# A change to a kernel

A Trainium2 kernel in Tile. Each change is traced through the code before it is run; then its result is given, and at the end why.

## The inputs

From the reference program:

~~~python
D_MODEL = 1024
BATCH = 1
SEQ = 2048
DEPTH = 1
DEC_BATCH = 8
DEC_SEQ = 1
PAST_LEN = 512
PAGE_SIZE = 128
HEAD_DIM_A = 64
N_HEADS_A = 6
D_A = N_HEADS_A * HEAD_DIM_A
D_B = D_MODEL - D_A
N_HEADS_B = 4
HEAD_DIM_B = D_B // N_HEADS_B
DILATED_BRANCHES = ((128, 1), (512, 4), (2048, 16))
WINDOW_MAX = 2048
N_BUCKETS = 32
REL_MAX_DIST = 2048
CONV_W = 4
MLSTM_CHUNK = 128
D_FF = 4 * D_MODEL
N_GATES = 2 * N_HEADS_B
D_IN = 3 * D_A + 2 * D_B + N_GATES
SPLITS = [D_A, 2 * D_A, 3 * D_A, 3 * D_A + D_B, 3 * D_A + 2 * D_B]
EPS = 1e-6
NEG = -1e30
kernel_name = "hybrid_dilated_attn_mlstm_decode_step"
_first_inputs = setup_inputs
_narrow_inputs = setup_inputs
~~~

The reference program's inputs, by name, type and shape:

~~~text
x_prompt: float32 [1, 2048, 1024]
x_sample: float32 [8, 1, 1024]
cache_win_k: float32 [1, 8, 512, 6, 64]
cache_win_v: float32 [1, 8, 512, 6, 64]
state_conv: float32 [1, 8, 3, 640]
state_C: float32 [1, 8, 4, 160, 160]
state_n: float32 [1, 8, 4, 160]
state_m: float32 [1, 8, 4]
rel_bias: float32 [32, 6]
norm1_g: float32 [1, 1024]
w_in: float32 [1, 1024, 2440]
gate_bias: float32 [1, 8]
conv_w: float32 [1, 4, 640]
conv_b: float32 [1, 640]
wq_head: float32 [1, 4, 160, 160]
wk_head: float32 [1, 4, 160, 160]
attn_out_g: float32 [1, 384]
mh_norm_g: float32 [1, 640]
skip: float32 [1, 640]
w_out: float32 [1, 1024, 1024]
norm2_g: float32 [1, 1024]
w_ff1: float32 [1, 1024, 4096]
w_ff2: float32 [1, 4096, 1024]
final_g: float32 [1024]
~~~

## The kernel

This version passes the check below. Parts that the changes do not touch are left out, as marked.

~~~python
import math
from contextlib import ExitStack
import numpy as np
import concourse.bass as bass
import concourse.tile as tile
from concourse import mybir
from concourse.masks import make_identity
F32 = mybir.dt.float32
F32R = mybir.dt.float32r
BF16 = mybir.dt.bfloat16
AF = mybir.ActivationFunctionType
OP = mybir.AluOpType
AX = mybir.AxisListType
P = 128
D = 1024
S = 2048
NB = 8
T = S + NB
KD = 8
NT = 16
DA = 384
DB = 640
H = 4
E = 160
HA = 6
HD = 64
# ... lines 27 to 30 left out
VW = HA * (HD + 1)
# ... lines 32 to 52 left out
def body(tc, I, O):
    nc = tc.nc
    pinned = [False]
    class Pin:
        def __init__(self, eng):
            self.eng = eng
# ... lines 59 to 72 left out
    def pool(es, name, bufs=1, side="left", space=None):
        kw = dict(space=space) if space is not None else dict(side=side)
        return es.enter_context(tc.tile_pool(name=name, bufs=bufs, reuse_waits="tile", **kw))
    es = scope()
    consts = pool(es, "consts")
    small = pool(es, "small", 3)
    dram = es.enter_context(tc.tile_pool(name="dram", bufs=1, space=bass.MemoryType.DRAM))
# ... lines 80 to 83 left out
    q_d = [dram.tile([DA, S], F32, name=f"q{x}_d") for x in "hl"]
    k_d = [dram.tile([DA, S], F32, name=f"k{x}_d") for x in "hl"]
    v_d = dram.tile([HA, S, HD + 1], F32, name="v_d")
    xbT_d = dram.tile([DB, S], F32, name="xbT_d")
    cT_d = dram.tile([DB, S], F32, name="cT_d")
    G1_d = dram.tile([DB, S], F32, name="G1_d")
    G2_d = dram.tile([DB, S], F32, name="G2_d")
    oB_d = dram.tile([DB, S], F32, name="oB_d")
    R_d = [dram.tile([S, RW], F32, name=f"R{b}_d") for b in range(3)]
# ... lines 93 to 95 left out
    tr_d = dram.tile([3, P, HA * 384], F32, name="tr_d")
    qs_d = dram.tile([NB, DA], F32, name="qs_d")
    ks_d = dram.tile([NB, DA], F32, name="ks_d")
    vs_d = dram.tile([NB, VW], F32, name="vs_d")
    x2_d = dram.tile([T, D], F32, name="x2_d")
    h2_d = [dram.tile([D, n], F32, name=f"h2{i}_d") for i, n in enumerate((1024, 1032))]
# ... lines 102 to 106 left out
    osT = [consts.tile([P, KD, NB], F32R, name=f"osT{i}") for i in range(2)]
# ... lines 108 to 112 left out
    mprev = consts.tile([P, NT + 1, H], F32, name="mprev")
    mbig = consts.tile([P, P], F32, name="mbig")
    pcol = consts.tile([P, 5, 31], F32, name="pcol")
# ... lines 116 to 121 stand in the diff
        return rsqrt(v, n, 1)
    def rsqrt(v, n, w):
        l = small.tile([P, w], F32, name=f"rs_l{w}")
        act.activation(l[:n], v[:n], AF.Ln)
        y = small.tile([P, w], F32, name=f"rs_y{w}")
        act.activation(y[:n], l[:n], AF.Exp, scale=-0.5)
        a = small.tile([P, w], F32, name=f"rs_a{w}")
# ... lines 129 to 134 left out
        o = small.tile([P, w], F32, name=f"rs_o{w}")
        vec.tensor_tensor(o[:n], y[:n], a[:n], op=OP.mult)
        return o
    def split(hi, lo, src, eng=None):
        last_hi[0] = act.activation(hi, src, AF.Copy)
        last_lo[0] = (eng or vec).tensor_tensor(lo, src, hi.bitcast(F32), op=OP.subtract)
# ... lines 141 to 144 left out
    def norm_x(jk, xt, n, g):
        ss = small.tile([P, 1], F32, name="ss")
        act.activation(jk[:n], xt[:n], AF.Square, accum_out=ss[:n])
        r = rms_rstd(ss[:n], n, D)
        vec.scalar_tensor_tensor(xt[:n], xt[:n], r[:n], g[:n], op0=OP.mult, op1=OP.mult)
    def move_x(psp, xt, n, pieces):
        for i in range(2):
            pt = psp.tile([P, 4, P], F32, name="ptp", tag="t")
            for k in range(4):
                pe.transpose(pt[:, k, :n], xt[:n, (4 * i + k) * P:(4 * i + k + 1) * P], ident[:n, :n])
            for hi, lo, c0, a, b in pieces:
                kk = slice(4 * i, 4 * i + 4)
                split(hi[:, kk, c0:c0 + b - a], lo[:, kk, c0:c0 + b - a], pt[:, :, a:b])
    def wm_prep(pool, psp, MT, wq_n, wk_n):
        wT = {}
        for name, nat in (("wq_head", wq_n), ("wk_head", wk_n)):
            w = I[name][0]
# ... lines 162 to 231 left out
    def setup_gates(wp, ps):
# ... lines 233 to 254 left out
        pt = ps.tile([W, P], F32, name="ptp", tag="t")
# ... lines 256 to 260 left out
        pt = ps.tile([P, W], F32, name="ptp", tag="t")
# ... lines 262 to 264 left out
        pt = ps.tile([P, W], F32, name="ptp", tag="t")
        pe.matmul(pt, sel, fl(cmT), start=True, stop=True)
# ... lines 267 to 281 left out
        act.activation(emt, emt, AF.Exp, scale=-1.0)
# ... lines 283 to 288 left out
        for src, dst in ((Mt, MtT_d), (ws, wsT_d)):
            pt = ps.tile([W, P], F32, name="ptp", tag="t")
            pe.transpose(pt, fl(src), ident)
            sT = wp.tile([W, P], F32, name="sT", bufs=2)
            vec.tensor_copy(sT, pt)
            nc.sync.dma_start(dst, sT)
        nc.sync.dma_start(O["p_m"][0], mprev[0:1, NT])
    def logsig(wp, out, f, n, shape):
        ab = wp.tile(shape, F32, name="ls_ab")
        vec.scalar_tensor_tensor(ab[:n], f, -1.0, f, op0=OP.mult, op1=OP.max)
        act.activation(ab[:n], ab[:n], AF.Exp, scale=-1.0)
        act.activation(ab[:n], ab[:n], AF.Ln, bias=1.0)
        vec.scalar_tensor_tensor(out[:n], f, 0.0, ab[:n], op0=OP.min, op1=OP.subtract)
    def merge(wk, Rs, n, ga):
        M = HD + 1
        mn = wk.tile([P, HA, 1], F32, name="mn")
        vec.tensor_tensor(mn, Rs[0][:, :, M:], Rs[1][:, :, M:], op=OP.min)
        vec.tensor_tensor(mn, mn, Rs[2][:, :, M:], op=OP.min)
        d = wk.tile([P, 3, HA, 1], F32, name="dw")
# ... lines 308 to 310 left out
        sh = [P, HA, M]
# ... lines 312 to 317 left out
        rd = wk.tile([P, HA, 1], F32, name="rd")
        vec.reciprocal(rd, acc[:, :, HD:])
        o = wk.tile([P, DA], F32, name="o", bufs=1)
        ov = o.rearrange("p (h e) -> p h e", e=HD)
        vec.tensor_tensor(ov, acc[:, :, :HD], rd.to_broadcast([P, HA, HD]), op=OP.mult)
        ss = small.tile([P, 1], F32, name="ss")
        act.activation(Rs[1][:, :, :HD], ov, AF.Square, accum_out=ss)
# ... lines 325 to 330 stand in the diff
        yield
        pT = wk.tile([P, H, 256], F32, name="ppT")
        for h0 in (0, 2):
# ... lines 334 to 339 left out
            for i in range(2):
                act.activation(pT[:, h0 + i], pq[i], AF.Copy)
# ... lines 342 to 347 left out
        for h in range(H):
            rs = slice(32 * h, 32 * h + 32)
            act.activation(pz[rs, h], pq[rs], AF.Copy)
        yield cp, pT, pz
    def chunk(wk, ps, c, pair, St, v1):
# ... lines 353 to 355 left out
        ts = slice(t0, t0 + P)
        xb = wk.tile([P, 5, P], F32, name="xbc")
# ... lines 358 to 364 stand in the diff
                          MtT_d[H * c:H * c + H].rearrange("h t -> (h t)").partition_broadcast(P))
        gp.tensor_tensor(Mb, Mb, mbig[:, None, :].to_broadcast([P, H, P]), op=OP.add)
        Em = wk.tile([P, H, P], F32, name="Em")
# ... lines 368 to 374 stand in the diff
        psA = ps.tile([P, H, P], F32, name="psA", tag="s", bufs=2)
        for h in range(H):
# ... lines 377 to 381 left out
        for src, dst, kind in ((xb, v1, 0), (cp, None, 1)):
            pt = ps.tile([P, 4, P], F32, name="pt", tag="t")
            for j in range(4):
                pe.transpose(pt[:, j], src[:, j] if kind == 0 else src[:, j, cs], ident)
            p4 = ps.tile([P, P], F32, name="pt", tag="t")
            pe.transpose(p4, src[:, 4] if kind == 0 else src[:, 4, cs], ident)
            p4v = p4.rearrange("p (h e) -> p h e", e=32)
            if kind == 0:
                act.activation(v1[:, :, 0:P], pt, AF.Copy)
                act.activation(v1[:, :, P:E], p4v, AF.Copy)
# ... lines 392 to 396 left out
        if c:
            wb = wk.tile([P, H, P], F32, name="wb", bufs=1)
            gp.tensor_tensor(wb, wr, pT[:, :, cs], op=OP.mult)
            wz = wk.tile([P, H, P], F32, name="wz", bufs=1)
            gp.tensor_tensor(wz, wr, pz[:, :, cs], op=OP.mult)
# ... lines 402 to 412 left out
        for j, uu, dd in parts:
            if c:
                vec.scalar_tensor_tensor(Sn[:, j], So[:, j], dd, uu, op0=OP.mult, op1=OP.add)
# ... lines 416 to 418 left out
        ss = wk.tile([P, H], F32, name="hss")
        den = wk.tile([P, H], F32, name="hden")
        jk = wk.tile([P, E], BF16, name="hjk", bufs=1)
        nus = wk.tile([P, H, E + 1], F32, name="nus", bufs=1)
        for i in range(2):
# ... lines 424 to 430 left out
            act.activation(nus[:, 2 * i:2 * i + 2], nu, AF.Copy)
        vec.tensor_tensor(den, nus[:, :, E], emt[:, c], op=OP.max)
        vec.scalar_tensor_tensor(den, nus[:, :, E], -1.0, den, op0=OP.mult, op1=OP.max)
        for h in range(H):
            act.activation(jk, nus[:, h, :E], AF.Square, accum_out=ss[:, h:h + 1])
# ... lines 436 to 438 left out
        vec.tensor_tensor(ss, ss, rd, op=OP.mult)
        vec.tensor_tensor(ss, ss, rd, op=OP.mult)
        vec.tensor_scalar(ss, ss, 1.0 / E, EPS, op0=OP.mult, op1=OP.add)
        r = rsqrt(ss, P, H)
# ... lines 443 to 449 left out
        pt = ps.tile([P, 4, P], F32, name="pt", tag="t")
        for j in range(4):
            pe.transpose(pt[:, j], hb[:, j], ident)
        p4 = ps.tile([P, P], F32, name="pt", tag="t")
        pe.transpose(p4, hb[:, 4], ident)
# ... lines 455 to 461 stand in the diff
            for v0, v1_, tag in ((0, P, "n"), (P, E + 1, "n")):
                n = v1_ - v0
                pc = ps.tile([P, E], F32, name="pc", tag="n", bufs=2)
                pe.matmul(pc[:n], S_[:, h, v0:v1_], wk_n[:, h], start=True, stop=False)
                pe.matmul(pc[:n], S_[rs, 4, v0:v1_], wk_n[rs, 4], start=False, stop=True)
                cb = wk.tile([P, E], F32, name="cb")
                act.activation(cb[:n], pc[:n], AF.Copy, scale=ISE)
                m = min(n, E - v0)
                nc.sync.dma_start(O["p_C"][0, 0, h, v0:v0 + m], cb[:m])
                if n > m:
                    nc.sync.dma_start(O["p_n"][0, 0, h:h + 1], cb[m:m + 1])
    def sample_attn(ps, psm):
        sA = scope()
        sp = pool(sA, "spa", 2, "right")
        nb48 = sp.tile([48, 3, 384], F32, name="nb48", bufs=1)
        nc.sync.dma_start(nb48, tb_d.rearrange("b h y -> h b y"))
        kc = I["cache_win_k"][0].rearrange("b t h e -> b t (h e)")
        vc = I["cache_win_v"][0].rearrange("b t h e -> b t (h e)")
        W0 = 512
        sc = [sp.tile([P, NB, HA], F32, name=f"sc{i}", bufs=1) for i in range(2)]
        def loads(b, src, new):
            x = sp.tile([P, DA], F32, name="kx", bufs=4)
            nc.sync.dma_start(x, src[b, W0 - P:])
            y = sp.tile([97, DA], F32, name="ky", bufs=4)
            nc.sync.dma_start(y[1:97], src[b, 0:W0 - P:4])
            if new is ks_d:
                nc.sync.dma_start(y[0:1], ks_d[b:b + 1])
            else:
                nc.sync.dma_start(y[0:1].rearrange("p (h e) -> p h e", e=HD),
                                    vs_d[b:b + 1].rearrange("p (h e) -> p h e", e=HD + 1)[:, :, :HD])
            return x, y
        def k_loads(b):
            qb = sp.tile([P, DA], F32, name="qbr", tag="qbr")
            nc.sync.dma_start(qb, qs_d[b].partition_broadcast(P))
            return loads(b, kc, ks_d), qb
        nxt = k_loads(0)
        pend = []
        def reduce_k():
            for i, b, t_, n in pend.pop(0):
                vec.tensor_reduce(sc[i][:n, b], t_[:n].rearrange("p (h e) -> p h e", e=HD), axis=AX.X, op=OP.add)
# ... lines 502 to 517 left out
        pt = ps.tile([48, 225], F32, name="pt", tag="t")
# ... lines 519 to 537 left out
        pt = ps.tile([P, 2, 48], F32, name="pt", tag="t")
# ... lines 539 to 555 left out
        for i in range(2):
            hs = slice(HD * i, HD * i + HD)
            vec.tensor_copy(oT[hs], po[hs, :, i::2].rearrange("p b j -> p j b"))
        yield
        pt = ps.tile([NB, 3, P], F32, name="pt", tag="t")
# ... lines 561 to 563 left out
        ss = sp.tile([NB, 1], F32, name="sss", bufs=1)
        jk = sp.tile([NB, DA], BF16, name="sjk", bufs=1)
        act.activation(jk, acc, AF.Square, accum_out=ss)
# ... lines 567 to 570 left out
        pt = ps.tile([P, 3, NB], F32, name="pt", tag="t")
# ... lines 572 to 576 left out
    def cache_copies():
        for src, dst in (("cache_win_k", "s_k"), ("cache_win_v", "s_v")):
            sv = I[src][0].rearrange("b t h e -> b t (h e)")
            ov = O[dst][0].rearrange("b t h e -> b t (h e)")
            for b in range(NB):
                for r in range(0, 512, 128):
                    r1 = min(r + 128, 511)
# ... lines 584 to 589 left out
    def sample_mlstm(ps, wq_n, wk_n):
# ... lines 591 to 597 left out
        for wn, dd, scl in ((wq_n, qm_d, 1.0), (wk_n, km_d, ISE)):
# ... lines 599 to 607 left out
        pt = ps.tile([NB, 4, P], F32, name="pt", tag="t")
        for j in range(4):
            pe.transpose(pt[:, j], xb_s[:, j], ident)
        p4 = ps.tile([NB, 4, 32], F32, name="pt", tag="t")
# ... lines 612 to 645 left out
        jk = sp.tile([P, E], F32, name="jkm", tag="tm")
        dt_ = sp.tile([P, 4], F32, name="dotm", bufs=1)
        vec.tensor_tensor(jk, qP, kP, op=OP.mult)
        vec.tensor_reduce(dt_[:, 0:1], jk, axis=AX.X, op=OP.add)
        vec.tensor_tensor(jk, qP, nP, op=OP.mult)
# ... lines 651 to 706 left out
        pt = ps.tile([P, 5, NB], F32, name="pt", tag="t")
        for j in range(5):
            pe.transpose(pt[:, j], hp[:, j], ident[:NB, :NB])
        ob = sp.tile([P, 5, NB], F32, name="obs", bufs=1)
        vec.tensor_tensor(ob, G2_s, pt, op=OP.mult)
# ... lines 712 to 715 left out
    BLK = [(0, 344), (344, 340), (684, 340), (1024, 344), (1368, 344), (1712, 344)]
# ... lines 717 to 724 left out
    def norm_and_v():
# ... lines 726 to 729 left out
        g1 = p1.tile([P, D], F32, name="g1", bufs=1)
        gb = p1.tile([P, 8], F32, name="gb", bufs=1)
        vts = [p1.tile([P, HA, HD + 1], F32, name=f"vt{i}", bufs=1) for i in range(2)]
        xts = [p1.tile([P, D], F32, name="xt", bufs=3) for _ in range(3)]
        jks = [p1.tile([P, D], BF16, name=f"jk{i}", bufs=1) for i in range(2)]
# ... lines 735 to 738 left out
        def load_x(t):
            xt = xts[t]
            nc.sync.dma_start(xt, I["x_prompt"][0, t * P:(t + 1) * P, :])
# ... lines 742 to 748 left out
        nc.scalar.dma_start(g1, I["norm1_g"][0].partition_broadcast(P))
# ... lines 750 to 755 left out
        nc.scalar.dma_start(gb, I["gate_bias"][0].partition_broadcast(P))
        for vt in vts:
            gp.memset(vt[:, :, HD:], 1.0)
        for r0, src in ((0, I["state_conv"][0].rearrange("b i c -> (b i) c")), (24, I["conv_w"][0]),
                        (28, I["conv_b"]), (29, I["skip"]), (30, I["mh_norm_g"])):
            n = src.shape[0]
            sv = src.rearrange("r (h c) -> r h c", c=E)
            nc.gpsimd.dma_start(prow[r0:r0 + n, :4 * P].rearrange("r (h c) -> r h c", c=P), sv[:, :, :P])
            nc.gpsimd.dma_start(prow[r0:r0 + n, 4 * P:].rearrange("r (h c) -> r h c", c=32), sv[:, :, P:])
        def get_x(t):
# ... lines 766 to 768 left out
            xt = p1.tile([P, D], F32, name="xt", bufs=3)
            nc.sync.dma_start(xt[:n], I["x_prompt"][0, t * P:t * P + P, :] if t < NT else I["x_sample"][:, 0, :])
            return xt
        def norm(t):
            if t > NT:
                return None
            xt = get_x(t)
            norm_x(jks[t % 2], xt, P if t < NT else NB, g1)
            return xt
        def where(t):
            return (P if t < NT else NB,) + tuple(XT[min(t // 8, 1)]) + (t * P - 1024 * min(t // 8, 1),)
# ... lines 780 to 785 stand in the diff
        move(0, first)
        split_wv(1)
# ... lines 788 to 790 left out
        sraw.close()
        for t in range(NT + 1):
            n, xh, xl, cc = where(t)
            c0 = t * P
# ... lines 795 to 800 left out
                move(t + 1, ahead)
                ahead = norm(t + 2)
# ... lines 803 to 816 stand in the diff
        vec.tensor_copy(pcol, pp)
        for cols, f in (((24, 29), 0.5), ((29, 31), 0.5)):
            vec.tensor_scalar(pcol[:, :, cols[0]:cols[1]], pcol[:, :, cols[0]:cols[1]], f, None, op0=OP.mult)
        s1.close()
# ... lines 821 to 825 left out
    def load_w(col, rem=False, q=nc.sync, pl=None):
        n = 3 if pl is None else 1
        pl = pl or wp
        wh = pl.tile([P, KD, P], F32R, name="wh", bufs=n)
        wl = pl.tile([P, KD, P], F32R, name="wl", bufs=n)
        raw = pl.tile([P, KD, P], F32, name="wraw")
# ... lines 832 to 840 left out
    wp = pool(swp, "wp", 2, "right")
    def proj(psp, tag, wh, wl, bi):
        b0, n = BLK[bi]
        b0 -= 1024 * (bi // 3)
        xh, xl = XT[bi // 3]
        ps = psp.tile([P, 512], F32, name="pmm", tag=tag, bufs=4 if tag == "mm" else 2)
        for k in range(KD):
            mm3(ps[:, :n], wh[:, k], wl[:, k], xh[:, k, b0:b0 + n], xl[:, k, b0:b0 + n], k == 0, k == KD - 1)
        return ps
    def project_qk():
        s1 = scope()
        ev = pool(s1, "evq", 2, "right")
        def to_rows(which, j, bi, qb):
            b0, n = BLK[bi]
            last = bi == 5
            m = n - NB if last else n
            if which == "k":
# ... lines 858 to 861 left out
                    pe.transpose(pt[:wi, i], qb[:, i * P:i * P + wi], ident)
                kt = ev.tile([P, 3, P], F32, name="kt")
# ... lines 864 to 885 stand in the diff
                    m = n - NB if last else n
                    hi = ev.tile([P, 344], F32R, name="qhi")
                    lo = ev.tile([P, 344], F32R, name="qlo")
                    if which == "k":
                        qb = ev.tile([P, 344], F32, name="qb", bufs=3)
                        act.activation(qb[:, :n], ps[:, :n], AF.Copy)
                        split(hi[:, :n], lo[:, :n], qb[:, :n])
                    else:
                        act.activation(hi[:, :n], ps[:, :n], AF.Copy, scale=-0.125)
                        vec.scalar_tensor_tensor(lo[:, :n], ps[:, :n], -0.125, hi[:, :n].bitcast(F32),
                                                 op0=OP.mult, op1=OP.subtract)
                        if last:
# ... lines 898 to 904 stand in the diff
                    sw0.close()
                    setup_bias(pool(sset, "setb", 1, "right"), pst)
                if which == "k" and j == 1:
                    sset.close()
# ... lines 909 to 919 stand in the diff
            xw = load_w(base, rem)
            ow = load_w(base + DB, rem)
# ... lines 922 to 925 left out
            for bi in range(3 * sb, 3 * sb + 3):
                b0, n = BLK[bi]
# ... lines 928 to 938 stand in the diff
                    vec.scalar_tensor_tensor(c[:, :m], xb[:, i:i + m], wc[i], c[:, :m], op0=OP.mult, op1=OP.add)
                if last:
# ... lines 941 to 944 left out
                    vec.scalar_tensor_tensor(c[:, m:n], xb[:, 3 + m:3 + n], wc[3], c[:, m:n], op0=OP.mult, op1=OP.add)
                    vec.tensor_copy(xb_s[:, j], xb[:, 3 + m:3 + n])
                    pt = pst.tile([P, P], F32, name="ptp", tag="t")
                    pe.transpose(pt[:11], xb[:, n - 8:n + 3], ident)
                    xr = ev.tile([11, P], F32, name="xr")
# ... lines 950 to 963 stand in the diff
                g1 = ev.tile([P, 344], F32, name="g1t")
# ... lines 965 to 977 stand in the diff
            hs = slice(HD * h, HD * h + HD)
            nb = wk.tile([P, 640], F32, name="nb")
            for b, (o, w) in enumerate(NBW):
                load_bias(nb[:, o:o + w], b, h)
            Q, KH, KL = (wk.tile([P, S], F32, name=x) for x in ("Q2", "KH", "KL"))
            for dst, lo, hi in ((Q, q_d[0], q_d[1]), (KH, k_d[0], k_d[0]), (KL, k_d[1], k_d[1])):
                nc.sync.dma_start(dst[:HD], lo[hs])
                nc.sync.dma_start(dst[HD:], hi[hs])
            return nb, Q.bitcast(F32R), KH.bitcast(F32R), KL.bitcast(F32R)
        def rows(t, b, g, rs, off, w):
            st = ((rs, P * rs), (4 * rs, rs), (16 * rs, rs))[b]
            row = (512 * g, 512 * g, 4 * g)[b]
            return bass.AP(tensor=t.tensor, offset=t.offset + row * rs + off, ap=[[st[0], P], [st[1], 4], [1, w]])
        def front(hd, b, tiles):
# ... lines 992 to 996 left out
            for e, (a, w, mn, vts) in enumerate(tiles):
                for i, K in enumerate((KH, KL)):
                    if w == 256:
                        mv, out, c0 = K[:, a - P * d:a + (P - 1) * d + 1:d], s_[:, e], 0
                    elif b == 0:
                        mv, out, c0 = K[:, 0:256], s_[:, e], 0
                    else:
                        mv = K.rearrange("p (z x r) -> p z r x", x=P, r=d)[:, a // (P * d), (a - e) % d:(a - e) % d + 2]
                        out, c0 = s_[:, e].rearrange("p (r x) -> p r x", r=2), e * P
                    pe.matmul(out, Q[:, a:a + (P - 1) * d + 1:d], mv, start=i == 0, stop=i == 1)
                sm = wk.tile([P, 256], F32, name="sm", bufs=3)
                vec.tensor_tensor_reduce(sm[:, :w], s_[:, e, c0:c0 + w], nb[:, o + bw - w:o + bw], 1.0, 3e38,
                                         OP.add, OP.min, mn)
                act.activation(ex[:, e, :w], sm[:, :w], AF.Exp, bias=mn, scale=-1.0)
            return ex
        def turn(tiles, ex):
            nks = [t[1] // P for t in tiles]
            pt = ps.tile([P, 2, 2, P], F32, name="pt", tag="t")
# ... lines 1015 to 1021 left out
                for e, nk in enumerate(nks):
                    vec.tensor_copy(pT[:, e, :nk], pt[:, e, :nk])
# ... lines 1024 to 1029 stand in the diff
                nk = w // P
                for kb in range(nk):
# ... lines 1032 to 1040 stand in the diff
            if pend:
                tiles, ex, *rest = pend.pop(0)
                turned.append((tiles, turn(tiles, ex), *rest))
        for h in range(HA):
            cur = hd
            for b in (2, 1, 0):
                vprev = None
# ... lines 1048 to 1056 stand in the diff
                        for t in (i, i + 1):
                            a = (512 * g + P * t, 512 * g + t, 4 * g + t)[b]
                            prev = None
                            if b == 0:
                                prev = V[:, t - 1] if t else (vprev[:, 3] if g else None)
                            elif b == 1 and g:
                                prev = vprev[:, t]
                            tiles.append((a, P if prev is None else 256, R4[:, t, HD + 1:],
                                          [V[:, t]] if prev is None else [prev, V[:, t]]))
                        ex = front(cur, b, tiles)
                        if len(pend) == DEPTH:
                            flush()
                        pend.append((tiles, ex, i, R4, dst))
                        yield
# ... lines 1071 to 1076 stand in the diff
        for _ in range(0 if i<1 else 1 if i<4 else 2):
            next(sa_, None)
    for _ in sa_:
        pass
    sx0.close()
    spA.close()
# ... lines 1083 to 1089 left out
    sev.close()
    swp.close()
    sx1.close()
    def mlstm(wk):
# ... lines 1094 to 1097 left out
        for _ in wm_prep(pool(s1, "wm", 1, "right"), ps, MT, wq_n, wk_n):
            yield
        s1.close()
# ... lines 1101 to 1108 left out
        for c in range(NT):
            if c % 2 == 0:
                for pair in mk_pair(wk, ps, c * P, MT, pzs[(c // 2) % 2]):
                    yield
# ... lines 1113 to 1118 stand in the diff
                if i % 2:
                    next(sg, None)
                yield
# ... lines 1122 to 1127 stand in the diff
        yield
    with tc.issue_after(last_tanh[0].ins):
        act.preload_act_table_set(LNEXP)
    s1 = scope()
    def load_wout():
        wo = I["w_out"][0]
# ... lines 1134 to 1148 left out
    mls = pool(sml, "mls", 2, "right")
# ... lines 1150 to 1158 left out
    sat.close()
    pw = pool(s1, "pw", 1, "left")
    woh = pw.tile([P, KD, D], F32R, name="woh")
    wol = pw.tile([P, KD, D], F32R, name="wol")
    pod = pool(s1, "pod", 2, "left")
    def part_m(t):
# ... lines 1165 to 1167 left out
        nc.sync.dma_start(od, cm_(oB_d)[:, :, t * P:(t + 1) * P])
# ... lines 1169 to 1188 left out
        pt = psp.tile([P, 3, P], F32, name="ptp", tag="t")
# ... lines 1190 to 1194 left out
    def project_out(t, om, oa, xs, pos, mid):
# ... lines 1196 to 1198 left out
        for i, x_ in enumerate(xs):
            ds = slice(w * i, w * i + w)
            nc.sync.dma_start(x_[:n], I["x_prompt"][0, t0:t0 + P, ds] if t < NT else I["x_sample"][:, 0, ds])
        for ks, ops in (((3, 4, 5, 6, 7), om), ((0, 1, 2), oa)):
# ... lines 1203 to 1206 left out
            if ops is om:
# ... lines 1208 to 1211 left out
        for i, x_ in enumerate(xs):
            nc.sync.dma_start(x2_d[t0:t0 + n, w * i:w * i + w], x_[:n])
    def fetch(pl, t, n_=None):
        n = P if t < NT else NB
        xt = pl.tile([P, D], F32, name="xt2", bufs=n_)
        nc.sync.dma_start(xt[:n], x2_d[t * P:t * P + n])
        return xt
# ... lines 1219 to 1221 left out
    praw = pool(sraw, "praw", 3, "right")
    wo_gen = load_wout()
    o = None
    for _ in ml_:
        for _ in range(NW):
            next(wo_gen, None)
        if o is None:
# ... lines 1229 to 1231 left out
    sraw.close()
# ... lines 1233 to 1239 left out
    sml.close()
    spB.close()
# ... lines 1242 to 1247 left out
    ORDER = {1: (5, 1, 2, 3, 6, 4, 7), 2: (5, 3, 1, 2, 6, 4, 7)}
    SB = ((0, 512, 1), (1024, 516, 2))
    def phase_c(om, o):
# ... lines 1251 to 1269 stand in the diff
            hd = h2_d[sb].rearrange("(i k p) t -> i p k t", i=2, p=P)
            for i in range(2):
                pt = pst.tile([P, 4, P], F32, name="ptp", tag="t")
# ... lines 1273 to 1279 stand in the diff
        for sb in range(2):
            for c in range(2):
                for ph in (1, 2):
                    for p in ORDER[ph]:
# ... lines 1284 to 1286 left out
                        for j in range(2 if ph == 1 else 4):
                            bunits.append(dict(sb=sb, c=c, ph=ph, p=p, j=j))
                        for ds in dsets:
                            for f0 in range(0, 8, nf):
# ... lines 1291 to 1294 left out
                                steps.append(dict(sb=sb, c=c, ph=ph, p=p, ds=ds, fs=range(f0, f0 + nf), b0=base,
# ... lines 1296 to 1298 left out
        for j, u_ in enumerate(bunits):
            lag = 3 - u_["j"] if u_["ph"] == 1 else 2
            u_["es"] = max(u_["first"] - lag, bunits[j - 4]["last"] + 1 if j >= 4 else -9, bunits[j - 1].get("es", -9) if j else -9)
            u_["ss"] = u_["es"] - 1
            u_["ls"] = u_["ss"] - 1
# ... lines 1304 to 1306 left out
        nb_ = dict(ls=0, ss=0, es=0)
        gpp, spq = Pin(nc.gpsimd), Pin(nc.sync)
        late_sq = []
        def kept(d):
# ... lines 1311 to 1314 left out
            f0, c0 = P * d["fs"][0], P * d["ds"][0]
            return sum_d[d["c"], d["p"]][f0:f0 + P * nf, c0:c0 + P * nd].rearrange("(i p) d -> p i d", p=P)
        def a_load(s):
# ... lines 1318 to 1320 left out
            if d["sb"] and kept(d) is not None:
# ... lines 1322 to 1325 left out
            for (r, q), name in zip([x for x in blocks[:2] if x], ("ax", "ay")):
                x = wst.tile([P, 4 * 256], F32, name=name, bufs=3 if name == "ax" else 2)
                if d["ph"] == 1:
                    f0 = 2048 * d["c"] + 1024 * r + P * d["fs"][0]
                    src = w1[512 * q:512 * q + 512, f0:f0 + 256].rearrange("(k p) f -> p k f", p=P)
                    spq.dma_start(x.rearrange("p (k f) -> p k f", k=4), src)
                else:
                    nf, nd = len(d["fs"]), len(d["ds"])
                    f0 = 2048 * d["c"] + 1024 * q + P * d["fs"][0]
                    c0 = 512 * r + P * d["ds"][0]
                    src = w2[f0:f0 + P * nf, c0:c0 + P * nd].rearrange("(i p) d -> p i d", p=P)
# ... lines 1337 to 1358 left out
        def b_load(j):
# ... lines 1360 to 1366 left out
            for (kh, th), name in zip(blocks, names):
                nb = 2 if name == "bx" else 1
                x = wst.tile([P, 2, 516], F32, name=name, bufs=nb)[:, :, :W]
                r0 = 512 * kh + 256 * u_["j"]
# ... lines 1371 to 1409 left out
        def put(dst, src, sign, new, nb):
            if nb > 1:
                dst = dst.rearrange("p (n w) -> p n w", n=nb)
            if new:
                act.activation(dst, src, AF.Copy, scale=float(sign))
            else:
                vec.tensor_tensor(dst, dst, src, op=OP.add if sign > 0 else OP.subtract)
# ... lines 1417 to 1421 left out
        def run_step(s, pool_, acc):
# ... lines 1423 to 1435 left out
            if ph == 1:
                av = [a.rearrange("p (k f) -> p k f", k=4) for a in (ah, al)]
                bu = [bunits[d["b0"] + j]["x"] for j in range(2)]
                for i, f in enumerate(d["fs"]):
# ... lines 1440 to 1443 left out
                    for blk, sign in PROD_C[p]:
# ... lines 1445 to 1449 left out
                        put(cv, pf, sign, new, nb)
                        if (blk, p) in (((0, 1), 3), ((1, 0), 4), ((1, 1), 6), ((0, 0), 7)):
                            done.append(cv)
                    square()
                    late_sq.extend(done)
            else:
                av = [a.rearrange("p (i d) -> p i d", i=nf) for a in (ah, al)]
                for dl, dp in enumerate(d["ds"]):
# ... lines 1458 to 1461 left out
                    for i, f in enumerate(d["fs"]):
                        bh, bl = bunits[d["b0"] + f // 2]["x"]
                        bh, bl = bh[:, f % 2], bl[:, f % 2]
                        for x_, y_, a, b in ((av[0], bh, f == 0, False), (av[0], bl, False, False), (av[1], bh, False, f == 7)):
                            for n in range(nb):
                                pe.matmul(pf[:, n, :w], x_[:, i, dsl], y_[:, n * w:n * w + w], start=a, stop=b)
                    if d["fs"][-1] == 7:
                        pv = pf[:, :, :w] if nb > 1 else pf[:, 0, :w]
                        for blk, sign in PROD_C[p]:
                            new = (blk, dp) not in first
                            first[blk, dp] = True
                            put(acc[:, 4 * blk[0] + dp, blk[1] * W:blk[1] * W + W], pv, sign, new, nb)
        def half(xt, acc, base, t, i):
# ... lines 1475 to 1478 left out
            xv = xt[:n, 512 * i:512 * i + 512]
            vec.tensor_tensor(xv, xv, pt[:n].rearrange("p k d -> p (k d)"), op=OP.add)
        def final(xt, t):
            t0, n = t * P, P if t < NT else NB
            jk = stg.tile([P, D], BF16, name="jkc", bufs=1)
            ss = small.tile([P, 1], F32, name="ss")
            act.activation(jk[:n], xt[:n], AF.Square, accum_out=ss[:n])
            r = rms_rstd(ss[:n], n, D)
            vec.scalar_tensor_tensor(xt[:n], xt[:n], r[:n], fg[:n], op0=OP.mult, op1=OP.mult)
            nc.sync.dma_start(O["y_prompt"][0, t0:t0 + n] if t < NT else O["y_sample"][:, 0], xt[:n])
        moving = None
        for t in range(1, NT + 1):
            n = P if t < NT else NB
# ... lines 1492 to 1509 stand in the diff
                ahead(t - 17)
# ... lines 1511 to 1517 stand in the diff
        copies = cache_copies()
        NE = 5
        sq3 = pc.tile([P, 3, NE], F32, name="sq3")
        bg, ready = [], []
        acc = None
        for s, d in enumerate(steps):
# ... lines 1524 to 1526 left out
            if new_phase:
                if ph == 1:
                    first.clear()
                if sb == 1 and c == 0 and ph == 1:
                    sps.close()
                    psf = pool(st, "psg", 3, space=PSUM)
                if ph == 2 and c == 0:
                    first.clear()
                    acc = ap_.tile([P, KD, 1032], F32, name="acc")
# ... lines 1536 to 1549 left out
            for _ in range(3 if sb and c and ph == 2 else 1):
                if bg and (c or s % 3 == 0):
                    bg.pop(0)()
            if ph == 2:
                next(copies, None)
            if d["end"] and ph == 2 and c == 1:
                late, early = range(13, NT + 1), range(8, 13)
                if p == 7 and not sb or p == 6 and sb:
                    held = {}
                    def job(t, stop, acc=acc, base=base, held=held):
                        if t - 1 in held:
                            x_ = held.pop(t - 1)
# ... lines 1562 to 1568 left out
                elif p == 4 and sb:
                    xts = {}
                    def add(t, ks, acc=acc, base=base):
                        x_, t0, n = xts[t], t * P, len(ks)
# ... lines 1573 to 1577 left out
                        jk = stg.tile([P, D], BF16, name="jkc", bufs=1)
                        act.activation(jk[:, :P * n], xv, AF.Square, accum_out=sq3[:, n - 2 if n > 2 else ks[0] // 2, t - 8:t - 7])
                    def start(t, add=add):
                        k = t - 8
                        x_ = rp.tile([P, 2, 516], F32, name=f"R01{k}" if k < 4 else "R000")
# ... lines 1583 to 1591 left out
                elif p == 7 and sb:
# ... lines 1593 to 1604 left out
                    for t in early:
                        x_, k = xts[t], t - 8
# ... lines 1607 to 1623 left out
def kernel(**inputs):
# ... lines 1625 to 1627 left out
    arrays, I, O = {}, {}, {}
    for name in _INS + ["oh"]:
        a = np.ascontiguousarray(bucket_onehot() if name == "oh" else inputs[name])
        arrays[f"in_{name}_dram"] = a
        I[name] = nc.dram_tensor(f"in_{name}_dram", a.shape, mybir.dt.from_np(a.dtype), kind="ExternalInput").ap()
    for i, (name, shape) in enumerate(_OUTS):
        O[name] = nc.dram_tensor(f"out_{i}_dram", shape, F32, kind="ExternalOutput").ap()
# ... lines 1635 to 1638 left out
~~~

## The check

Each version is built for the chip and then run in the instruction-level simulator with its race detector on. The run must end, and the outputs must be finite and agree with the reference within bounds. A version can fail by a data race, a semaphore race, a deadlock, NaN or inf, wrong values, a read of memory that it has not written, or a refusal by the build. The simulator fills memory that was never written with NaN and refuses most reads of bytes that still belong to an earlier tile. Tile gives a tile its slot at its first write; tiles of one tag take their slots in the order in which the code first writes them, while other ready work may be reordered; a deadlock over slots is found when the kernel is built.

## Change 1, to the kernel above

~~~diff
--- before.py
+++ after.py
@@ -116,6 +116,15 @@
     halo = consts.tile([P, 5, 3], F32, name="halo")
     last_tanh, last_lo, last_hi = [None], [None], [None]
     cm_ = lambda d: d.rearrange("(j p) t -> p j t", p=P)
+    class Stores:
+        def __init__(self):
+            self.held = []
+        def put(self, dst, src):
+            self.held.append((dst, src))
+        def go(self):
+            for dst, src in self.held:
+                nc.sync.dma_start(dst, src)
+            self.held = []
     def rms_rstd(ss, n, dim):
         v = small.tile([P, 1], F32, name="rs_v")
         vec.tensor_scalar(v[:n], ss, 1.0 / dim, EPS, op0=OP.mult, op1=OP.add)
@@ -325,6 +334,7 @@
         r = rms_rstd(ss, P, DA)
         vec.scalar_tensor_tensor(o, o, r, ga, op0=OP.mult, op1=OP.mult)
         return o
+    obs = Stores()
     def mk_pair(wk, ps, t0, MT, pz):
         cp = wk.tile([P, 5, 256], F32, name="cp")
         nc.sync.dma_start(cp, cT_d.rearrange("(j p) t -> p j t", p=P)[:, :, t0:t0 + 256])
@@ -358,7 +368,7 @@
         nc.sync.dma_start(xb, cm_(xbT_d)[:, :, ts])
         G1 = wk.tile([P, 5, P], F32, name="G1c")
         nc.sync.dma_start(G1, cm_(G1_d)[:, :, ts])
-        G2 = wk.tile([P, 5, P], F32, name="G2c")
+        G2 = wk.tile([P, 5, P], F32, name="G2c", bufs=3)
         nc.sync.dma_start(G2, cm_(G2_d)[:, :, ts])
         Mb = wk.tile([P, H, P], F32, name="Mb")
         nc.sync.dma_start(Mb.rearrange("p h t -> p (h t)"),
@@ -368,7 +378,7 @@
         for h in range(H):
             act.activation(Em[:, h], Mb[:, h], AF.Exp, bias=u[:, c, h:h + 1], scale=-1.0)
         if c:
-            wr = wk.tile([P, H, P], F32, name="wr", bufs=1)
+            wr = wk.tile([P, H, P], F32, name="wr")
             nc.sync.dma_start(wr.rearrange("p h t -> p (h t)"),
                               wsT_d[H * c:H * c + H].rearrange("h t -> (h t)").partition_broadcast(P))
         yield
@@ -455,7 +465,7 @@
         vec.tensor_tensor(G2[:, 0:4], G2[:, 0:4], pt, op=OP.mult)
         vec.tensor_tensor(G2[:, 4], G2[:, 4], p4, op=OP.mult)
         gp.tensor_tensor(G2, G2, G1, op=OP.add)
-        nc.sync.dma_start(cm_(oB_d)[:, :, ts], G2)
+        obs.put(cm_(oB_d)[:, :, ts], G2)
     def final_state(wk, ps, S_, wk_n):
         for h in range(H):
             rs = slice(32 * h, 32 * h + 32)
@@ -780,6 +790,7 @@
         def move(t, xt):
             n, xh, xl, cc = where(t)
             move_x(pst, xt, n, [(xh, xl, cc, 0, n)])
+        vst = Stores()
         pinned[0] = True
         first = norm(0)
         split_wv(0)
@@ -803,14 +814,16 @@
             pv = psm.tile([P, 512], F32, name="pmm", tag="mm")
             for k in range(KD):
                 mm3(pv[:n, :392], xh[:, k, cc:cc + n], xl[:, k, cc:cc + n], wvh[:, k], wvl[:, k], k == 0, k == KD - 1)
+            vst.go()
             vt = vts[t % 2]
             act.activation(vt[:n, :, :HD], pv[:n, :DA].rearrange("p (h e) -> p h e", e=HD), AF.Copy)
             vec.tensor_tensor(gat[:n, t], pv[:n, DA:392], gb[:n], op=OP.add)
             if t < NT:
-                nc.sync.dma_start(v_d[:, c0:c0 + P].rearrange("h p e -> p h e"), vt)
-                nc.sync.dma_start(O["p_v"][0, 0, c0:c0 + P], vt[:, :, :HD])
+                vst.put(v_d[:, c0:c0 + P].rearrange("h p e -> p h e"), vt)
+                vst.put(O["p_v"][0, 0, c0:c0 + P], vt[:, :, :HD])
             else:
-                nc.sync.dma_start(vs_d, vt[:NB].rearrange("p h e -> p (h e)"))
+                vst.put(vs_d, vt[:NB].rearrange("p h e -> p (h e)"))
+        vst.go()
         pp = pst.tile([P, 5, 31], F32, name="ptp", tag="t")
         for j in range(5):
             pe.transpose(pp[:, j], prow[:, j * P:(j + 1) * P], ident[:31, :31])
@@ -864,22 +877,24 @@
                 act.activation(kt[:, :2], pt[:, :2], AF.Copy)
                 act.activation(kt[:w, 2], pt[:w, 2], AF.Copy)
                 ko = O["p_k"][0, 0].rearrange("t h e -> t (h e)")[:, j * P:(j + 1) * P]
-                nc.sync.dma_start(ko[b0:b0 + 2 * P].rearrange("(i p) c -> p i c", p=P), kt[:, :2])
-                nc.sync.dma_start(ko[b0 + 2 * P:b0 + m], kt[:w, 2])
+                qst.put(ko[b0:b0 + 2 * P].rearrange("(i p) c -> p i c", p=P), kt[:, :2])
+                qst.put(ko[b0 + 2 * P:b0 + m], kt[:w, 2])
             if last:
                 pt = pst.tile([P, P], F32, name="ptp", tag="t")
                 pe.transpose(pt[:NB], qb[:, m:n], ident)
                 st_ = ev.tile([NB, P], F32, name="qs8")
                 vec.tensor_copy(st_, pt[:NB])
-                nc.sync.dma_start((ks_d if which == "k" else qs_d)[:, j * P:(j + 1) * P], st_)
+                qst.put((ks_d if which == "k" else qs_d)[:, j * P:(j + 1) * P], st_)
         sset = scope()
         later = []
+        qst = Stores()
         for which, dst, off in (("k", k_d, DA), ("q", q_d, 0)):
             for j in range(3):
                 wh, wl = w0 if which == "k" and j == 0 else load_w(off + j * P, q=nc.gpsimd)
                 for bi in (range(6) if which == "k" else (5, 0, 1, 2, 3, 4)):
                     b0, n = BLK[bi]
                     ps = proj(psm, "mm", wh, wl, bi)
+                    qst.go()
                     if later:
                         to_rows(*later.pop())
                     last = bi == 5
@@ -898,7 +913,7 @@
                             qb = ev.tile([P, 344], F32, name="qb", bufs=3)
                             act.activation(qb[:, m:n], ps[:, m:n], AF.Copy, scale=-0.125)
                     for dd, tt in zip(dst, (hi, lo)):
-                        nc.sync.dma_start(dd[j * P:(j + 1) * P, b0:b0 + m], tt[:, :m].bitcast(F32))
+                        qst.put(dd[j * P:(j + 1) * P, b0:b0 + m], tt[:, :m].bitcast(F32))
                     if which == "k" or last:
                         later.append((which, j, bi, qb))
                 if which == "k" and j == 0:
@@ -909,11 +924,13 @@
                     setup_gates(pool(sset, "setg", 1, "right"), pst)
                 if which == "k" and j == 2:
                     sset.close()
+        qst.go()
         s1.close()
     project_qk()
     sev = scope()
     ev = pool(sev, "ev", 2, "right")
     def xbob(sb, psm, tag, pst):
+        xst = Stores()
         for j in (4, 0, 1, 2, 3):
             rem = j == 4
             base = 3 * DA + (0 if rem else E * j)
@@ -928,11 +945,12 @@
                 last = bi == 5
                 m = n - NB if last else n
                 p_ = proj(psm, tag, *xw, bi)
+                xst.go()
                 xb = ev.tile([P, 347], F32, name="xb")
                 vec.tensor_copy(xb[:, :3], halo[:, j])
                 act.activation(xb[:, 3:3 + n], p_[:, :n], AF.Copy)
                 vec.tensor_copy(halo[:, j], xb[:, m:m + 3])
-                nc.sync.dma_start(xbT_d[j * P:(j + 1) * P, b0:b0 + m], xb[:, 3:3 + m])
+                xst.put(xbT_d[j * P:(j + 1) * P, b0:b0 + m], xb[:, 3:3 + m])
                 c = ev.tile([P, 344], F32, name="c")
                 vec.tensor_scalar(c[:, :m], xb[:, 0:m], wc[0], cb, op0=OP.mult, op1=OP.add)
                 for i in (1, 2, 3):
@@ -950,14 +968,14 @@
                     vec.tensor_copy(xr, pt[:11])
                     for dst, r0, r1 in ((O["p_conv"][0, 0], 0, 3), (O["s_conv"][0, :, 2, :], 3, 11)):
                         if rem:
-                            nc.sync.dma_start(dst.rearrange("r (h c) -> r h c", c=E)[:, :, P:E],
+                            xst.put(dst.rearrange("r (h c) -> r h c", c=E)[:, :, P:E],
                                               xr[r0:r1].rearrange("r (h c) -> r h c", c=32))
                         else:
-                            nc.sync.dma_start(dst[:, E * j:E * j + P], xr[r0:r1])
+                            xst.put(dst[:, E * j:E * j + P], xr[r0:r1])
                 e = ev.tile([P, 344], F32, name="e")
                 act.activation(e[:, :n], c[:, :n], AF.Tanh)
                 vec.scalar_tensor_tensor(c[:, :n], e[:, :n], 1.0, c[:, :n], op0=OP.add, op1=OP.mult)
-                nc.sync.dma_start(cT_d[j * P:(j + 1) * P, b0:b0 + m], c[:, :m])
+                xst.put(cT_d[j * P:(j + 1) * P, b0:b0 + m], c[:, :m])
                 po = proj(psm, tag, *ow, bi)
                 so = ev.tile([P, 344], F32, name="so")
                 last_tanh[0] = act.activation(so[:, :n], po[:, :n], AF.Tanh, scale=0.5)
@@ -965,13 +983,14 @@
                 vec.tensor_scalar(g1[:, :n], so[:, :n], 1.0, sk, op0=OP.add, op1=OP.mult)
                 vec.tensor_tensor(g1[:, :n], g1[:, :n], c[:, :n], op=OP.mult)
                 vec.tensor_scalar(so[:, :n], so[:, :n], 1.0, mg, op0=OP.add, op1=OP.mult)
-                nc.sync.dma_start(G1_d[j * P:(j + 1) * P, b0:b0 + m], g1[:, :m])
-                nc.sync.dma_start(G2_d[j * P:(j + 1) * P, b0:b0 + m], so[:, :m])
+                xst.put(G1_d[j * P:(j + 1) * P, b0:b0 + m], g1[:, :m])
+                xst.put(G2_d[j * P:(j + 1) * P, b0:b0 + m], so[:, :m])
                 if last:
                     vec.tensor_copy(cs_s[:, j], c[:, m:n])
                     vec.tensor_copy(G1_s[:, j], g1[:, m:n])
                     vec.tensor_copy(G2_s[:, j], so[:, m:n])
                 yield
+        xst.go()
     def attention(wk):
         NBW = ((0, 256), (256, 256), (512, P))
         def load_head(h):
@@ -1024,6 +1043,7 @@
             return pT
         def weigh(tiles, pT, i, R4, dst):
             if i == 0:
+                rst.go()
                 acc_o[0] = ps.tile([P, 4, HD + 1], F32, name="po", tag="o", bufs=1)
             po = acc_o[0]
             for e, (_, w, _, vts) in enumerate(tiles):
@@ -1032,9 +1052,16 @@
                     pe.matmul(po[:, i + e], pT[:, e, kb], vts[kb], start=kb == 0, stop=kb == nk - 1)
             if i:
                 act.activation(R4[:, :, :HD + 1], po, AF.Copy)
-                nc.sync.dma_start(dst, R4)
+                rst.put(dst, R4)
         hd = load_head(0)
         pend, turned, acc_o, DEPTH = [], [], [None], 2
+        rst = Stores()
+        def load_group(h, b, g):
+            V = wk.tile([P, 4, HD + 1], F32, name="V", bufs=6)
+            nc.sync.dma_start(V, rows(v_d, b, g, HD + 1, h * S * (HD + 1), HD + 1))
+            return V
+        groups = [(h, b, g) for h in range(HA) for b in (2, 1, 0) for g in range(4)]
+        vnext = load_group(*groups.pop(0))
         def flush():
             if len(turned) == 1:
                 weigh(*turned.pop(0))
@@ -1048,9 +1075,8 @@
                 if b == 0 and h + 1 < HA:
                     hd = load_head(h + 1)
                 for g in range(4):
-                    V = wk.tile([P, 4, HD + 1], F32, name="V", bufs=4)
-                    nc.sync.dma_start(V, rows(v_d, b, g, HD + 1, h * S * (HD + 1), HD + 1))
-                    R4 = wk.tile([P, 4, HD + 2], F32, name="R4", bufs=3)
+                    V, vnext = vnext, load_group(*groups.pop(0)) if groups else None
+                    R4 = wk.tile([P, 4, HD + 2], F32, name="R4", bufs=4)
                     dst = rows(R_d[b], b, g, RW, h * (HD + 2), HD + 2)
                     for i in (0, 2):
                         tiles = []
@@ -1071,6 +1097,7 @@
                     vprev = V
         while pend or turned:
             flush()
+        rst.go()
         yield
     sa_ = sample_attn(pst, psm)
     for i, _ in enumerate(xbob(0, psm, "mm", pst)):
@@ -1113,6 +1140,8 @@
             cur = chunk(wk, ps, c, pair, St, v1[c % 2])
             for i in range(4):
                 next(cur)
+                if not i:
+                    obs.go()
                 if i and prev is not None:
                     yield
                     next(prev, None)
@@ -1122,6 +1151,7 @@
             prev = cur
         for _ in prev:
             yield
+        obs.go()
         for _ in sg:
             yield
         final_state(wk, ps, St[NT % 2], wk_n)
@@ -1251,19 +1281,24 @@
         st = scope()
         pc = pool(st, "pc", 1, "right")
         poa = pool(s1, "poa", 1, "left")
-        stg = pool(st, "stg", 2, "right")
+        stg = pool(st, "stg", 1, "right")
         wst = pool(st, "wst", 1, "right")
         shs = scope()
         hst = pool(shs, "hst", 1, "right")
+        sth = pool(shs, "sth", 3, "right")
         sps = scope()
         pst = pool(st, "psct", 2, space=PSUM)
         psf = pool(sps, "psf", 6, space=PSUM)
-        g2 = pc.tile([P, D], F32, name="g")
-        nc.sync.dma_start(g2, I["norm2_g"][0].partition_broadcast(P))
+        g2 = pc.tile([P, KD], F32, name="g2")
+        nc.sync.dma_start(g2, I["norm2_g"][0].rearrange("(k p) -> p k", p=P))
         w1 = I["w_ff1"][0]
         w2 = I["w_ff2"][0]
         def prep_norm(xt, n):
-            norm_x(stg.tile([P, D], BF16, name="jkc", bufs=1), xt, n, g2)
+            jk = stg.tile([P, D], BF16, name="jkc", bufs=1)
+            ss = small.tile([P, 1], F32, name="ss")
+            act.activation(jk[:n], xt[:n], AF.Square, accum_out=ss[:n])
+            r = rms_rstd(ss[:n], n, D)
+            act.activation(xt[:n], xt[:n], AF.Copy, scale=r[:n])
         def prep_move(xt, t, n):
             sb = min(t // 8, 1)
             c0 = t * P - SB[sb][0]
@@ -1273,7 +1308,8 @@
                 for k in range(4):
                     pe.transpose(pt[:, k, :n], xt[:n, (4 * i + k) * P:(4 * i + k + 1) * P], ident[:n, :n])
                 hs = hst.tile([P, 4, P], F32, name="hs")
-                act.activation(hs[:, :, :n], pt[:, :, :n], AF.Copy)
+                for k in range(4):
+                    act.activation(hs[:, k, :n], pt[:, k, :n], AF.Copy, scale=g2[:, 4 * i + k:4 * i + k + 1])
                 nc.sync.dma_start(hd[i, :, :, c0:c0 + n], hs[:, :, :n])
         sum_d = {(c, p): dram.tile([1024, 512], F32, name=f"sum{c}{p}_d") for c in range(2) for p in PROD_A if PROD_A[p][1]}
         steps, bunits = [], []
@@ -1492,18 +1528,16 @@
             oa = part_a(t, o, pst, poa)
             def mid():
                 nonlocal om, o
-                if moving is not None:
-                    prep_move(*moving)
                 if t < NT:
                     om, o = part_m(t + 1), merged(t + 1)
             if t == 1:
-                x_ = fetch(stg, 0)
+                x_ = fetch(sth, 0)
                 prep_norm(x_, P)
                 moving = (x_, 0, P)
-            xt = stg.tile([P, D], F32, name="xt2")
+            xt = sth.tile([P, D], F32, name="xt2")
             pos = [psf.tile([P, 1, 512], F32, name="pf1", tag="f1")[:, 0] for _ in range(2)]
             project_out(t, om, oa, [xt], pos, mid)
-            moving = None
+            prep_move(*moving)
             prep_norm(xt, n)
             moving = (xt, t, n)
             if t >= 12:
@@ -1511,7 +1545,8 @@
         prep_move(*moving)
         shs.close()
         s1.close()
-        fg = pc.tile([P, D], F32, name="g")
+        stg = pool(st, "stf", 2, "right")
+        fg = stg.tile([P, D], F32, name="g", bufs=1)
         nc.sync.dma_start(fg, I["final_g"].partition_broadcast(P))
         rp = pool(st, "rp", 1, "left")
         ap_ = pool(st, "accp", 1, "left")
~~~

### Trace

1. Hunks in order.
 - `Stores`: a list of (dst, src) pairs. `put` appends, `go` issues `nc.sync.dma_start` and empties the list.
 - `obs` with chunk: the oB_d store is held; G2c gets `bufs=3`, wr goes from 1 to the pool's 2.
 - norm_and_v: `vst` holds the v_d, p_v and vs_d stores out of vt0/vt1.
 - project_qk: `qst` holds the p_k, ks_d/qs_d and k_d/q_d stores out of kt, qs8, qhi, qlo.
 - xbob: `xst` holds stores out of xb, xr, c, g1t, so.
 - attention: `rst` holds the R4 store; V is loaded one group ahead (bufs 4 to 6); R4 bufs 3 to 4.
 - mlstm: `obs.go()` at i=0 and after the last chunk.
 - phase_c: stg has bufs 1, a new sth has 3 xt2, g2 becomes [P, 8] and is applied after the transpose, prep_move leaves `mid`, and stf is opened for the final gain.

2. vst. At t, `vst.go()` comes before `act.activation(vt[:n, :, :HD], ...)`. For t=0 the list is empty. At t=1, go issues the stores of vt0 and then vt1 is written. At t=2, go issues vt1's stores and vt0 is rewritten; vt0's stores were issued at t=1, so the write follows them in program order and Tile orders the WAR. At t=16, go issues tile 15's stores and vt0 rows 0 to 7 are written; the `vst.go()` after the loop issues vs_d. Every store is issued once, with the tile as first meant.

3. qst. Trip 0: proj, empty go, then hi, lo, qb; two puts; `later` gets one entry. Trip 1: go stores trip 0's hi and lo; `to_rows` writes kt and puts two stores; new hi and lo go to the second slots. Trip 2: go issues kt, hi and lo of trip 1 before slot 0 is rewritten. At most one generation is held, against bufs 2.
 Is qs8 different? It is put in to_rows after a last block and issued on the next trip. For q, bi=5 comes first, so its to_rows runs on the bi=0 trip of the same j; nothing stays in `later` at the end, since the closing q trip is bi=4. The closing `qst.go()` stands before `s1.close()`, so ev still exists. sample_attn's reads of qs_d and ks_d follow project_qk. `qst` is bound before to_rows is first called. Closed.

4. xst. Trip 0 writes xb, c, e, so, g1 into slot 0 and yields with the puts held. Trip 1 runs `p_ = proj(...)`, then go, then slot 1. Trip 2's go frees slot 1's generation. One generation is held, two slots exist.
 Does any code change a held tile after its put? c is put after its `scalar_tensor_tensor` with e; g1 and so are put after their last vector write; xb is only read after its put. No.
 The last store: `xst.go()` comes after the final yield, so the generator must be resumed once more than its 15 yields. xbob(0) is run by `for i, _ in enumerate(xbob(0, ...))`, which exhausts it. The driver of xbob(1) is in left-out lines 1083 to 1089 and is not guessed at. The attention generator has 144+1 yields, so there is room for a sixteenth resume, but no printed line shows it.

5. R4. Items k count half groups; group G has items 2G and 2G+1. With DEPTH 2, trip k runs front(k), then weigh(k-3), then turn(k-2). R4_G is first written by front(2G), which passes `R4[:, t, HD+1:]` as the min output. weigh(2G+1) runs on trip 2G+4 and puts. The go is in weigh(2G+2), i==0, on trip 2G+5. By then R4_{G+1} and R4_{G+2} are written too; R4_{G+3} comes on trip 2G+6. Three are live and four slots exist. For the last group, 71, the closing flushes reach weigh(143) and `rst.go()` then runs before the yield, in the segment that already held the flushes. Closed by that line.

6. V. `V, vnext = vnext, load_group(*groups.pop(0)) if groups else None` parses as a pair whose second member is the conditional. `groups` is ordered h, then b in (2, 1, 0), then g, as the loops are. V_G is loaded at the start of group G-1, and vnext for group 0 before the loops. V_G is last read as a previous tile by weigh(2G+3), on trip 2G+6, inside group G+3. V up to G+4 has then been loaded: five live, six slots. V_{G+6}, which takes V_G's slot, is loaded at group G+5, later. No SP queue entry waits for an instruction that stands behind it. At group 71 the list is empty and vnext is None, unused. Closed.
 wk grows by 2 × 1056 B for V (1040 B padded to a multiple of 32) and 1056 B for R4; the pool's total cannot be formed.

7. obs. Chunk c's first next loads xb, G1, G2, Mb and wr; after it `obs.go()` runs. Chunk c-1 gets its later nexts at i = 1 to 3 of trip c and its put comes at its end, there. So on trip c+1 the G2 load of c+1 precedes the store of c-1: G2_{c-1}, G2_c and G2_{c+1} are live, exactly three.
 Does G2_{c+1} find a free slot? Its slot was G2_{c-2}'s, whose store was issued by the go of trip c, earlier on the same queue. The SP load waits for that store and not for one behind it, so there is no cycle. With two slots that load would have to wait for the store of c-1, which the code writes after it; `bufs=3` avoids that wait. After the loop, `for _ in prev: yield` ends chunk 15 and `obs.go()` issues the rest. oB_d is read by part_m, whose visible calls follow mlstm. wr with two slots only loosens a wait.

8. g2. `rearrange("(k p) -> p k", p=P)` gives g2[p, k] = g[128k + p]. In prep_move the transposed column of block 4i+k has feature (4i+k)·128+p on partition p, and the scale is `g2[:, 4 * i + k:4 * i + k + 1]`, [128,1]. The indices agree, and r[:n] is still applied per token before the transpose, so the product is the former one up to rounding.
 Legality: the Trainium skill's ScalarE page gives ACTIVATE a scale that may be a [128,1] per-partition pointer and lets it read PSUM. The strided load has a last step of 128 elements; the DMA page says this lowers to one descriptor per element: 1024 descriptors, slow but legal there. Whether the builder wants a marker for it is not stated.

9. prep_move's move. At t=1, `moving` is set to (x_, 0, P) before project_out; `prep_move(*moving)` follows it, so it is never None. Live xt2 tiles are t-1 and t; sth has three. The in-place `act.activation(xt[:n], xt[:n], AF.Copy, scale=r[:n])` follows the x2_d store in program order, and Tile orders that WAR. Tile t-1's h2 columns are written on trip t, so by `ahead` at t=12 tiles 0 to 11 are written and sb=0 needs 0 to 7. The last tile, 16, is moved by the prep_move before `shs.close()`.

10. Pools. sth sits above hst in shs and is closed with it, before stf opens on the same side above wst. `stg` is rebound and the nested functions read the new binding; fg is stored before `final` can be called. Bytes before the close: 32 + 2048 + 12288 = 14368, against 4096 + 8192 + 2048 = 14336. After it: 32 + 2048 + 8192 + 2048 + 4096 = 16416 against 14336, counting only printed tiles: 2080 B more. The margin is not printed.

11. Weighing. Every held store has a printed go before its slot comes round or its pool closes, except that xbob(1)'s last resume is unseen. The tightest access is the G2 load of chunk c+1, closed by three slots and the go of trip c. Remaining doubts are that hidden driver, 2 KiB late in phase_c, and the builder's view of the g2 load. No printed line leads to a failure, so the forecast is a pass.

Verdict before the run: it passes the check (chance of passing: 77 in 100).

### Result

The version passed the check. It also gave the right result on a Trainium2 chip.

## Why change 1 passed

A near version produced NaN or inf:

~~~text
NonfiniteError: qh_d_69 has 22016 nan elements, 16.796875%
~~~

From that version to this one:

~~~diff
--- before.py
+++ after.py
@@ -924,6 +924,6 @@
                     setup_gates(pool(sset, "setg", 1, "right"), pst)
                 if which == "k" and j == 2:
-                    qst.go()
-        sset.close()
+                    sset.close()
+        qst.go()
         s1.close()
     project_qk()
~~~

Each `put` is issued only by a later `qst.go()`, and inside the loops that call runs on the next trip. The last trip has no next one. In `project_qk` that trip is q, j = 2, bi = 4 (the q order is `(5, 0, 1, 2, 3, 4)`), which writes rows 256 to 383 and columns 1368 to 1711 of both q_d tensors. Only the `qst.go()` after both loops, before `s1.close()`, issues those two stores.

The near version calls it under `if which == "k" and j == 2:`, before any q trip. Its last q stores are never issued, so those DRAM bytes stay as the simulator filled them. The message fits: 22016 = 64 × 344, and 22016 of 64 × 2048 = 131072 is 16.796875%. That is one head's read `lo[hs]` of `q_d[0]`, named qh_d, lacking one 344-column block. Rows 256 to 383 hold heads 4 and 5; the reader is likely `load_head(4)`, the first to meet them. The rule comes from the code of `Stores`: nothing issues a held pair except `go`.

The other holders have closing calls too: `vst.go()`, `xst.go()`, `rst.go()` and `obs.go()`. Leaving those out was not run.

The trace in hindsight. The forecast was right. Step 3 decided it: it followed the last q trip to bi = 4 and named the closing `qst.go()` before `s1.close()`, the very line the near version misplaces. The final weighing ranked the G2 slots as tightest, and that count also holds: three live, three slots. Step 4 left the last resume of xbob(1) to left-out lines, step 7 took the number of yields in `chunk` partly from left-out lines, and step 10 had no printed margin. The pass settles these, and also step 8's doubt whether the builder takes the strided g2 load.

To carry over. When stores are held in a list and issued one trip later, find the last trip of the last loop in its real order and check that a flush follows it, outside every condition, before the source pool closes and before the first read.
